# A change to a kernel

A Trainium2 kernel in raw Bass. Each change is traced through the code before it is run; then its result is given, and at the end why.

## The inputs

From the reference program:

~~~python
D_MODEL = 1024
BATCH = 1
SEQ = 256
DEPTH = 1
GLA_HEADS = 4
GLA_DK = D_MODEL // 8
GLA_DV = D_MODEL // 4
GLA_LOWRANK = 16
GLA_GATE_NORM = 16.0
GLA_CHUNK = 64
MOBA_HEADS = 8
MOBA_HD = D_MODEL // 8
MOBA_BLOCK = 256
MOBA_TOPK = 3
MOBA_Q_CHUNK = 16
ROPE_THETA = 500000.0
ROPE_DIM = MOBA_HD // 4
PEER_HEADS = 8
PEER_NKEYS = 128
PEER_N_EXPERTS = PEER_NKEYS * PEER_NKEYS
PEER_DKEY = 256
PEER_TOPK = 16
PEER_TOKEN_CHUNK = 128
DEEPNORM_ALPHA = (2.0 * DEPTH) ** 0.25
DEEPNORM_BETA = (8.0 * DEPTH) ** -0.25
LN_EPS = 1e-5
RMS_EPS = 1e-6
NEG_INF = -1e30
GLA_QK_W = GLA_HEADS * GLA_DK
GLA_V_W = GLA_HEADS * GLA_DV
MOBA_W = MOBA_HEADS * MOBA_HD
IN_SPLITS = (GLA_QK_W, GLA_QK_W, GLA_V_W, GLA_V_W, GLA_LOWRANK, MOBA_W, MOBA_W, MOBA_W, D_MODEL, D_MODEL)
IN_IS_VALUE = (False, False, True, False, False, False, False, True, False, False)
IN_WIDTH = sum(IN_SPLITS)
IN_SPLIT_POINTS = tuple(int(v) for v in np.cumsum(IN_SPLITS)[:-1])
def setup_inputs(seed: int = 0) -> dict:
    key = jax.random.key(seed)
    ks = jax.random.split(key, 16)
    f32 = jnp.float32
    def nrm(k, shape, s):
        return jax.random.normal(k, shape, f32) * s
    col_scale = jnp.concatenate([jnp.full((w,), DEEPNORM_BETA if is_v else 1.0, f32)
                                 for w, is_v in zip(IN_SPLITS, IN_IS_VALUE)])
    return {
        "x": nrm(ks[0], (BATCH, SEQ, D_MODEL), 1.0),
        "w_in": nrm(ks[1], (DEPTH, D_MODEL, IN_WIDTH), D_MODEL ** -0.5) * col_scale,
        "gla_w_decay": nrm(ks[2], (DEPTH, GLA_LOWRANK, GLA_QK_W), GLA_LOWRANK ** -0.5),
        "gla_b_decay": nrm(ks[3], (DEPTH, GLA_QK_W), 0.1),
        "gla_norm_g": 1.0 + nrm(ks[4], (DEPTH, GLA_DV), 0.02),
        "w_out": nrm(ks[5], (DEPTH, D_MODEL, D_MODEL), D_MODEL ** -0.5 * DEEPNORM_BETA),
        "ln1_g": 1.0 + nrm(ks[6], (DEPTH, D_MODEL), 0.02),
        "ln1_b": nrm(ks[7], (DEPTH, D_MODEL), 0.02),
        "peer_w_q": nrm(ks[8], (DEPTH, D_MODEL, PEER_HEADS * PEER_DKEY), D_MODEL ** -0.5),
        "peer_sub_keys": nrm(ks[9], (DEPTH, 2, PEER_NKEYS, PEER_DKEY // 2), (PEER_DKEY // 2) ** -0.5),
        "peer_u": nrm(ks[10], (DEPTH, PEER_N_EXPERTS, D_MODEL), D_MODEL ** -0.5),
        "peer_v": nrm(ks[11], (DEPTH, PEER_N_EXPERTS, D_MODEL), DEEPNORM_BETA),
        "ln2_g": 1.0 + nrm(ks[12], (DEPTH, D_MODEL), 0.02),
        "ln2_b": nrm(ks[13], (DEPTH, D_MODEL), 0.02),
    }
def setup_inputs(seed=0):
    import zlib
    import numpy as np
    out = dict(_drawn_inputs(seed))
    spreads = {}
    factors = {'gla_norm_g': 3.701, 'ln2_g': 2.89, 'ln2_b': 2.747}
    for name, (base, spread) in spreads.items():
        noise = np.random.default_rng([zlib.crc32(name.encode()), seed]).standard_normal(out[name].shape)
        drawn = base * np.exp(spread * noise) if base else spread * noise
        out[name] = __import__('jax').numpy.asarray(drawn.astype(out[name].dtype))
    for name, factor in factors.items():
        out[name] = (out[name] * factor).astype(out[name].dtype)
    return out
~~~

## The kernel

This version passes the check below. Parts that the changes do not touch are left out, as marked.

~~~python
import numpy as np
import concourse.bass as bass
from concourse import mybir
from concourse.alu_op_type import AluOpType as ALU
F32 = mybir.dt.float32
F32R = mybir.dt.float32r
BF16 = mybir.dt.bfloat16
U32 = mybir.dt.uint32
ACT = mybir.ActivationFunctionType
AX = mybir.AxisListType
P = 128
SEQ, D = 256, 1024
NT = SEQ // P
KC = D // P
W = 1024
NS = 4
AHEAD = NS - 1
# ... lines 18 to 23 left out
PH, NK, TOPK = 8, 128, 16
# ... lines 25 to 27 left out
CW = 512
# ... lines 29 to 39 left out
TILES_IN = NCHUNK * 4
TILES_OUT = D // P
TILES_Q = PH * 2
TILES_U = NK
TILES_V = NK
T_OUT = TILES_IN
T_Q = T_OUT + TILES_OUT
T_U = T_Q + TILES_Q
T_V = T_U + TILES_U
# ... lines 49 to 60 left out
BLK = 8
HOTS = 2
GB = 4
# ... lines 64 to 66 left out
class Tile:
    def __init__(self, first, i=None, per=0):
        self.first, self.i, self.per = first, i, per
        self.slot = first % NS
    def plus(self, n):
        return Tile(self.first + n, self.i, self.per)
    def number(self, add=0):
        return self.first + add if self.i is None else self.i * self.per + (self.first + add)
    def round(self, times=1, add=0):
        r = self.first // NS * times + add
        return r if self.i is None else self.i * (self.per // NS * times) + r
class Chain:
    def __init__(self, eng, sem, spare):
        self.eng, self.sem, self.spare = eng, sem, spare
# ... lines 81 to 90 left out
    def wait(self):
        if self.i is None:
            self.eng.wait_ge(self.sem, self.n)
        else:
            hold(self.eng, self.sem, self.i * self.per + self.n, self.spare)
# ... lines 96 to 101 left out
def hold(eng, sem, value, spare):
    eng.wait_ge(sem, value)
    eng.sem_inc(spare, 1)
def layer(nc, x, xT, w_lr, w_tiles_in, w_tiles_out, w_tiles_q, w_tiles_u, w_tiles_v, w_decay,
# ... lines 106 to 108 left out
    def place(name, shape, dt=F32, alias=None):
        size = int(np.prod(shape[1:])) * (2 if dt is BF16 else 4)
        offset = at[0] if alias is None else alias
        t = nc.alloc_sbuf_tensor_at(name, shape, dt, offset=offset)
        if alias is None:
            at[0] += (size + 31) // 32 * 32
        return t
    ring_at = at[0]
    raw = place("raw", [P, NS, W])
    wlo = place("wlo", [P, NS, W], F32R, alias=ring_at)
    whi = place("whi", [P, NS, W], F32R)
    act_at = at[0]
    ahi = place("ahi", [P, KC, SEQ], F32R)
    alo = place("alo", [P, KC, SEQ], F32R)
    hot_size = BLK * P * 4
    hot_i = [place(f"hot_i{b}", [P, BLK, P], alias=act_at + b * hot_size) for b in range(2)]
    hot_j = [place(f"hot_j{b}", [P, BLK, P], alias=act_at + (2 + b) * hot_size) for b in range(2)]
    xt = place("xt", [P, NT, D])
    ident = place("ident", [P, P])
    keys = place("keys", [P, 2, NK])
# ... lines 129 to 166 left out
    assert at[0] <= nc.sbuf_usable_end, at[0]
    at[0] = work_at
    H = place("H", [P, NK, SEQ])
    SC = NK - 2 * PH
    tail_at = at[0]
    sel = place("sel", [P, 3, NT * P])
# ... lines 173 to 178 stand in the diff
    hot_at = at[0]
    qs = place("qs", [P, 2, SEQ])
    s_cur = place("s_cur", [P, 2, NK])
    s_cut = place("s_cut", [P, 2, NK])
    top = place("top", [P, 2, TOPK])
    topi = place("topi", [P, 2, TOPK], U32)
# ... lines 185 to 192 left out
    raw_ij = [place(f"raw_ij{b}", [P, 2, P, BLK], BF16, alias=hot_at + b * hot_size) for b in range(HOTS)]
# ... lines 194 to 196 left out
    hhi = place("hhi", [P, NS, SEQ], F32R)
    hlo = place("hlo", [P, NS, SEQ], F32R)
# ... lines 199 to 201 left out
    ps = nc.alloc_psum_tensor("ps", [P, 8, CW], F32)
    HID = (2, 3, 4, 5)
    Y_BANKS = (4, 5, 2, 3)
    DS_BANKS = ((4, 5), (6, 7), (4, 5))
    OUTB = (6, 7, 0, 1)
    names = ("raw_full0 raw_full1 raw_full2 raw_full3 in_xT0 in_xT1 in_xT2 in_xT3 in_lr in_x in_small in_ln1 in_ln2 hi_ready "
             "lo_ready_dve lo_ready_pool tiles_used evac_act evac_dve consts act_split_hi "
             "act_split_lo lr_done lr_copied z_done z_read roped mo_tp mo_qk mo_s mo_max mo_exp "
# ... lines 210 to 216 stand in the diff
        pass
    raw_full = [S[f"raw_full{n}"] for n in range(NS)]
    in_xT = [S[f"in_xT{n}"] for n in range(NS)]
    block = nc.Block()
    block.__enter__()
    def spare_hold(e, sem, value):
        hold(e, sem, value, S["spare"])
    @block.sync
    def _(sp):
        def load(tile, src, wait=True):
            if wait:
                sp.wait_ge(S["tiles_used"], tile.number(1 - NS))
            sp.dma_start(raw[:, tile.slot, :], src).then_inc(raw_full[tile.slot], 16)
        for k in range(NS):
# ... lines 231 to 237 left out
        for first, n, src, skip in ((0, TILES_IN, w_tiles_in, 1), (T_OUT, TILES_OUT, w_tiles_out, 0),
                                    (T_Q, TILES_Q, w_tiles_q, 0), (T_U, TILES_U, w_tiles_u, 0),
                                    (T_V, TILES_V, w_tiles_v, 0)):
            with sp.Fori(skip, n // NS) as i:
                for k in range(NS):
                    load(Tile(first + k, i, NS), src[bass.ds(i * NS + k, 1), :, :].rearrange("a p n -> p (a n)"))
        for t, ready in enumerate(("out_ready0", "out_ready")):
            for half in range(2):
                cols = slice(half * CW, (half + 1) * CW)
# ... lines 247 to 250 left out
    def _(pool):
        own = Chain(pool, S["pool_own"], S["spare"])
        def split_lo(tile):
            pool.wait_ge(S["hi_ready"], tile.number(1))
            pool.tensor_tensor(wlo[:, tile.slot, DVE_COLS:], raw[:, tile.slot, DVE_COLS:],
                               whi[:, tile.slot, DVE_COLS:].bitcast(F32), ALU.subtract)\
                .then_inc(S["lo_ready_pool"], 1)
        for m in range(AHEAD):
            split_lo(Tile(m))
# ... lines 260 to 276 left out
        pool.sem_inc(S["consts"], 1)
        for m in range(4):
            split_lo(Tile(m + AHEAD))
# ... lines 280 to 282 left out
        with pool.Fori(1, LOOPED - 2) as i:
            for k in range(4):
                split_lo(Tile(k, i, 4).plus(AHEAD))
        def rope():
            pool.wait_ge(S["in_small"], 96)
            for t in range(NT):
# ... lines 289 to 293 left out
                for n, (a, b) in enumerate(((x1, c), (x2, sn), (x1, sn), (x2, c))):
                    own.step(pool.tensor_tensor(rope_t[:, n, :, :], a, b, ALU.mult))
# ... lines 296 to 298 left out
                own.step(pool.tensor_tensor(x1, rope_t[:, 0, :, :], rope_t[:, 1, :, :], ALU.subtract))
# ... lines 300 to 302 left out
        for m in range(4 * (LOOPED - 2), 4 * LOOPED):
            split_lo(Tile(m + AHEAD))
            next(stretches, None)
        pool.sem_inc(S["roped"], 1)
        def ln_bias(b, done):
            for half in range(2):
                cols = slice(half * CW, (half + 1) * CW)
                pool.tensor_tensor(xt[:, 0, cols], xt[:, 0, cols], b[:, cols], ALU.add).then_inc(S[done], 1)
        for m in range(4 * LOOPED, T_Q - AHEAD):
            split_lo(Tile(m + AHEAD))
            for t in range(NT):
                if m == TIMES_NORM[t]:
                    pool.wait_ge(S["gates_f"], 1)
                    r = proj[:, t, AT["r_a"]:AT["r_a"] + D].rearrange("p (h v) -> p h v", v=GDV)
                    pool.tensor_tensor(r, r, gnorm[:, None, :].to_broadcast([P, GH, GDV]), ALU.mult)\
                        .then_inc(S["gates_p"], 1)
                if m == TIMES_GATE_B[t]:
# ... lines 320 to 322 left out
                    pool.tensor_tensor(yb, yb, proj[:, t, AT["gate_b"]:AT["gate_b"] + D], ALU.mult)\
                        .then_inc(S["gates_p"], 1)
        for k in range(AHEAD):
            tile = Tile(T_Q + k)
            pool.wait_ge(S["hi_ready"], tile.number(1))
            pool.tensor_tensor(wlo[:, tile.slot, :], raw[:, tile.slot, :], whi[:, tile.slot, :].bitcast(F32),
                               ALU.subtract).then_inc(S["lo_ready_pool"], 1)
            if k == 0:
                pool.wait_ge(S["in_ln1"], 32)
                pool.wait_ge(S["ln_times_g"], 1)
                ln_bias(b1b, "ln_done0")
        for m in range(T_Q, T_Q + 4):
# ... lines 335 to 343 stand in the diff
                if n >= HOTS:
                    pool.wait_ge(S["g_done"], n + 1 - HOTS)
                g = gateT[:, n * BLK:n * BLK + POOL_TOKS]
            else:
                pool.wait_ge(S["hot_ready"], i * GB + (b + 1))
                spare_hold(pool, S["g_done"], i * GB + (b + 1 - HOTS))
                g = gateT[:, bass.ds(i * (GB * BLK) + b * BLK, POOL_TOKS)]
            pool.tensor_tensor(hot_j[b % HOTS][:, 0:POOL_TOKS, :],
# ... lines 352 to 365 stand in the diff
            for k in range(NS):
                split_lo(Tile(T_V + k, i, NS).plus(AHEAD))
        split_lo(Tile(T_END - 1))
        pool.wait_ge(S["in_ln2"], 32)
        pool.wait_ge(S["ln_scaled"], 2)
        own.do(pool.tensor_tensor(xt[:, 0, :], xt[:, 0, :], g2b[:, :], ALU.mult))
        ln_bias(b2b, "out_ready0")
    @block.scalar
    def _(act):
        own = Chain(act, S["act_own"], S["spare"])
        def split_hi(tile):
            act.wait_ge(raw_full[tile.slot], tile.round(16, 16))
            act.activation(whi[:, tile.slot, :], raw[:, tile.slot, :], ACT.Copy)\
                .then_inc(S["hi_ready"], 1)
        def evac(c, bank, dst, reg):
            if reg:
                spare_hold(act, S["tiles_used"], c)
            else:
                act.wait_ge(S["tiles_used"], c)
            act.activation(dst, ps[:, bank, :], ACT.Copy).then_inc(S["evac_act"], 1)
        for k in range(NS):
            act.wait_ge(in_xT[k], 16)
            act.activation(ahi[:, 2 * k:2 * k + 2, :], xraw[:, 2 * k:2 * k + 2, :], ACT.Copy)\
                .then_inc(S["act_split_hi"], 1)
            if k < AHEAD:
                split_hi(Tile(k))
        for k in range(8):
            split_hi(Tile(k + AHEAD))
            if k % 4 == 3:
                evac(k + 1, 2 * (k // 4), proj[:, 0, k // 4 * CW:(k // 4 + 1) * CW], False)
            if k == 4:
                act.wait_ge(S["lr_done"], 1)
                act.activation(lrT[:, :], ps[0:GLR, 4, 0:SEQ], ACT.Copy).then_inc(S["lr_copied"], 1)
        with act.Fori(1, LOOPED // 2) as i:
            for k in range(8):
                tile = Tile(k, i, 8)
                split_hi(tile.plus(AHEAD))
                if k % 4 == 3:
                    evac(tile.number(1), 2 * (k // 4), proj[:, 0, bass.ds((i * 2 + k // 4) * CW, CW)], True)
        act.wait_ge(S["z_read"], 1)
        z, l = gla[0][:, :, :, :], gla[1][:, :, :, :]
        own.do(act.activation(l, z, ACT.Abs))
        own.do(act.activation(l, l, ACT.Exp, scale=-1.0))
        act.activation(l, l, ACT.Ln, bias=1.0).then_inc(S["gl_l"], 1)
# ... lines 410 to 415 stand in the diff
                act.activation(proj[:, t, AT["gate_a"] + CW:AT["gate_a"] + D], ps[:, 2 + t, :], ACT.Sigmoid)\
                    .then_inc(S["gate_a_ready"], 1)
        for m in range(4 * LOOPED, T_OUT):
            c, q = divmod(m, 4)
            h = head_at("exp", m)
            if h is not None:
# ... lines 422 to 427 left out
            if h is not None:
                act.wait_ge(S["mo_tp"], h + 1)
                act.activation(qk[:, h % 2, :], ps[:, 4, :], ACT.Copy).then_inc(S["mo_qk"], 1)
            if m == SILU:
# ... lines 432 to 435 left out
                act.sem_inc(S["gates_f"], 1)
            if m == GLA_COPIES:
                act.wait_ge(S["gl_mm"], 1)
                for t in range(NT):
                    act.activation(ksT[:, t, :, :].rearrange("p h d -> p (h d)"), ps[:, 4 + t, :], ACT.Copy)\
                        .then_inc(S["gl_ks"], 1)
            if m == GATE_B:
# ... lines 443 to 446 left out
                act.sem_inc(S["gates_f"], 1)
            for t in range(NT):
                if m == GLA_SSQ[t]:
# ... lines 450 to 453 left out
                    act.sem_inc(S["gl_ssq"], 1)
                if m == GLA_SQRT[t]:
                    act.wait_ge(S["gl_var"], t + 1)
                    act.activation(rrms[:, t * GH:(t + 1) * GH], ssq[:, t * GH:(t + 1) * GH], ACT.Sqrt)\
                        .then_inc(S["gl_sqrt"], 1)
            if m == GATE_A:
                act.wait_ge(S["tiles_used"], T_OUT - 4)
                act.activation(proj[:, :, AT["gate_a"]:AT["gate_a"] + CW], ps[:, 0:2, :], ACT.Sigmoid)\
# ... lines 462 to 467 stand in the diff
            if q == 3 and c == LOOPED + 1:
                act.wait_ge(S["gl_sum"], 1)
                own.do(act.activation(gla[1][:, :, :, :], gla[0][:, :, :, :], ACT.Exp,
                                      scale=-1.0 / GATE_NORM))
                own.step(act.activation(gla[0][:, :, :, :], gla[0][:, :, :, :], ACT.Exp,
                                        scale=1.0 / GATE_NORM))
# ... lines 474 to 477 left out
                               scale=1.0 / GATE_NORM).then_inc(S["gl_exp"], 1)
        def ln_sqrt(n, t):
            act.wait_ge(S["ln_var"], NT * n + t + 1)
            act.activation(rstd[:, t:t + 1], rstd[:, t:t + 1], ACT.Sqrt).then_inc(S["ln_sqrt"], 1)
        def layer_norm(n, t):
            ln_sqrt(n, t)
# ... lines 484 to 495 stand in the diff
                y_high(2)
                y_high(3)
                own.do(act.activation(gate_warm[:, :], ident[:, 0:1], ACT.Sqrt))
            if k == TILES_OUT - AHEAD:
                layer_norm(0, 0)
            if k == TILES_OUT - 1:
                ln_sqrt(0, 1)
        for t in range(NT):
            for j in range(2):
                act.wait_ge(S["x1_tp"], 2 * t + j + 1)
                act.activation(ahi[:, 4 * j:4 * j + 4, t * P:(t + 1) * P],
                               ps[:, 2 + 2 * t + j, :].rearrange("p (k n) -> p k n", n=P), ACT.Copy)\
                    .then_inc(S["act_split_hi"], 1)
        with act.Fori(0, TILES_Q // 4) as i:
            for k in range(4):
                tile = Tile(T_Q + k, i, 4)
                split_hi(tile.plus(AHEAD))
                act.wait_ge(S["tiles_used"], tile.number(1))
                act.activation(qs[:, k % 2, :], ps[:, HID[k], 0:SEQ], ACT.Copy).then_inc(S["q_copied"], 1)
        with act.Fori(0, NT * PH - 1) as i:
            for k in range(8):
                tile = Tile(T_U + k, i, 8)
                if k > 0:
                    split_hi(tile.plus(AHEAD))
                spare_hold(act, S["tiles_used"], tile.number(1))
                act.activation(H[:, bass.ds(i * 8 + k, 1), :].rearrange("p a n -> p (a n)"),
                               ps[:, HID[k % 4], 0:SEQ], ACT.Gelu).then_inc(S["hid_used"], 1)
# ... lines 523 to 544 stand in the diff
            for k in range(POOL_TOKS, BLK):
                last = act.activation(hot_j[b % HOTS][:, k, :], raw_ij[b % HOTS][:, 1, :, k], ACT.Copy,
                                      scale=gate8[:, b % HOTS, k - POOL_TOKS:k - POOL_TOKS + 1])
            last.then_inc(S["hots_wide"], 1)
        act.wait_ge(S["selT_done"], 1)
# ... lines 550 to 555 stand in the diff
        def split_h(tile):
            n = tile.number(-T_V)
            if tile.i is None:
                if tile.first - T_V >= NS:
                    act.wait_ge(S["tiles_used"], tile.number(1 - NS))
            else:
                spare_hold(act, S["tiles_used"], tile.number(1 - NS))
# ... lines 563 to 569 stand in the diff
        for k in range(4):
            split_h(Tile(T_V + k + AHEAD))
            split_hi(Tile(T_V + k + AHEAD))
        with act.Fori(1, TILES_V // 4 - 1) as i:
            for k in range(4):
                tile = Tile(T_V + k, i, 4).plus(AHEAD)
                split_h(tile)
                split_hi(tile)
        for m in range(T_END - 4 + AHEAD, T_END):
            split_h(Tile(m))
            split_hi(Tile(m))
        own.n += SEQ // BLK
# ... lines 582 to 585 left out
    def _(dve):
        own = Chain(dve, S["dve_own"], S["spare"])
        def split_lo(tile):
            dve.wait_ge(S["hi_ready"], tile.number(1))
            dve.tensor_tensor(wlo[:, tile.slot, 0:DVE_COLS], raw[:, tile.slot, 0:DVE_COLS],
                              whi[:, tile.slot, 0:DVE_COLS].bitcast(F32), ALU.subtract)\
                .then_inc(S["lo_ready_dve"], 1)
        for k in range(NS):
            dve.wait_ge(S["act_split_hi"], k + 1)
            dve.tensor_tensor(alo[:, 2 * k:2 * k + 2, :], xraw[:, 2 * k:2 * k + 2, :],
                              ahi[:, 2 * k:2 * k + 2, :].bitcast(F32), ALU.subtract)\
                .then_inc(S["act_split_lo"], 1)
            if k < AHEAD:
                split_lo(Tile(k))
        for k in range(8):
            split_lo(Tile(k + AHEAD))
            if k % 4 == 3:
                dve.wait_ge(S["tiles_used"], k + 1)
                dve.tensor_copy(proj[:, 1, k // 4 * CW:(k // 4 + 1) * CW], ps[:, 2 * (k // 4) + 1, :])\
# ... lines 605 to 612 left out
        dve.sem_inc(S["z_read"], 1)
        with dve.Fori(1, LOOPED // 2) as i:
            for k in range(8):
                tile = Tile(k, i, 8)
                split_lo(tile.plus(AHEAD))
                if k % 4 == 3:
                    spare_hold(dve, S["tiles_used"], tile.number(1))
                    dve.tensor_copy(proj[:, 1, bass.ds((i * 2 + k // 4) * CW, CW)],
                                    ps[:, 2 * (k // 4) + 1, :]).then_inc(S["evac_dve"], 1)
        def decay_sums():
            dve.wait_ge(S["gl_l"], 1)
            own.do(dve.scalar_tensor_tensor(out=gla[1][:, :, :, :].rearrange("p h c t -> p (h c t)"),
                                            in0=gla[0][:, :, :, :].rearrange("p h c t -> p (h c t)"), scalar=0.0,
                                            in1=gla[1][:, :, :, :].rearrange("p h c t -> p (h c t)"),
                                            op0=ALU.min, op1=ALU.subtract))
            yield
            dve.wait_ge(S["consts"], 1)
            for h in range(GH):
                own.step(dve.tensor_tensor_scan(gla[2][:, h, :, :].rearrange("p c t -> p (c t)"), scan_mask[:, :],
                                                gla[1][:, h, :, :].rearrange("p c t -> p (c t)"), 0.0,
                                                ALU.mult, ALU.add))
# ... lines 634 to 638 left out
            own.step(dve.tensor_tensor(rows(gla[0][:, :, :, :]), b_all,
                                       b_all[:, :, GC // 2 - 1:GC // 2].to_broadcast([P, GH * NCH, GC]),
                                       ALU.subtract))
            own.do(dve.tensor_tensor(rows(gla[4][:, :, :, :]),
                                     b_all[:, :, GC - 1:GC].to_broadcast([P, GH * NCH, GC]), b_all,
                                     ALU.subtract))
            dve.sem_inc(S["gl_sum"], 1)
        scale = HD ** -0.5
        def normalize(h):
            dve.wait_ge(S["mo_exp"], 2 * h + 2)
            own.step(dve.reciprocal(rrow[:, h % 2, :], rowsum[:, h % 4, :]))
            dve.wait_ge(S["mo_o"], h + 1)
            own.wait()
            for t in range(NT):
                last = dve.tensor_scalar(proj[:, t, h * HD:(h + 1) * HD], ps[:, 7, t * P:(t + 1) * P],
                                         rrow[:, h % 2, t:t + 1], None, ALU.mult)
            last.then_inc(S["mo_out"], 1)
# ... lines 656 to 661 stand in the diff
            own.do(dve.tensor_tensor(z, z, proj[:, t, AT["gate_a"] + half * CW:AT["gate_a"] + (half + 1) * CW],
                                     ALU.mult))
            dve.tensor_tensor(yb, yb, z, ALU.add).then_inc(S["y_ready"], 1)
        for m in range(4 * LOOPED, T_OUT):
            c, q = divmod(m, 4)
            h = head_at("normalize", m)
            if h is not None:
                normalize(h)
            h = head_at("maxima", m)
            if h is not None:
# ... lines 672 to 675 left out
                dve.tensor_scalar(nmax[:, h % 2, :], nmax[:, h % 2, :], -scale, None, ALU.mult)\
                    .then_inc(S["mo_max"], 1)
            h = head_at("probs_copy", m)
            if h is not None:
                dve.wait_ge(S["mo_pt"], h + 1)
                dve.tensor_copy(probsT[:, h % 2, :], ps[:, 6, 0:3 * P]).then_inc(S["mo_ptc"], 1)
            for b in range(2):
                if m == GLA_QK[b]:
# ... lines 684 to 687 left out
                    for n in (0, 3):
                        dve.scalar_tensor_tensor(out=part(n), in0=ps[:, 4 + b, :], scalar=GDK ** -0.5,
                                                 in1=part(n), op0=ALU.mult, op1=ALU.mult)
                    for n in (1, 4):
                        last = dve.tensor_tensor(part(n), ps[:, 6 + b, :], part(n), ALU.mult)
# ... lines 693 to 700 left out
            if m == GLA_STATE[0]:
                dve.wait_ge(S["gl_ds"], 1)
                own.do(dve.tensor_copy(state[:, 0, :, :].rearrange("p (b h) v -> p b (h v)", b=2), ps[:, 4:6, :]))
                dve.sem_inc(S["gl_state"], 1)
            for n in range(1, NCH - 1):
                if m == GLA_STATE[n]:
                    dve.wait_ge(S["gl_ds"], n + 1)
                    for h in range(GH):
                        bank = DS_BANKS[n][h // 2]
                        own.step(dve.scalar_tensor_tensor(out=state[:, n, h, :], in0=state[:, n - 1, h, :],
                                                          scalar=elast[:, h, n:n + 1],
                                                          in1=ps[:, bank, (h % 2) * GDV:(h % 2 + 1) * GDV],
                                                          op0=ALU.mult, op1=ALU.add))
                    own.wait()
                    dve.sem_inc(S["gl_state"], 1)
            for t in range(NT):
                four = slice(t * GH, (t + 1) * GH)
                if m == GLA_VAR[t]:
                    dve.wait_ge(S["gl_ssq"], t + 1)
                    dve.tensor_scalar(ssq[:, four], ssq[:, four], 1.0 / GDV, RMS_EPS, ALU.mult, ALU.add)\
                        .then_inc(S["gl_var"], 1)
                if m == GLA_RMS[t]:
# ... lines 723 to 725 left out
                    for h in range(GH):
                        f = proj[:, t, AT["r_a"] + h * GDV:AT["r_a"] + (h + 1) * GDV]
                        own.step(dve.scalar_tensor_tensor(out=f, in0=gla_banks(t, h),
                                                          scalar=rrms[:, t * GH + h:t * GH + h + 1], in1=f,
                                                          op0=ALU.mult, op1=ALU.mult))
                    own.wait()
            if m == Y_HALF:
                dve.wait_ge(S["gates_p"], 2 * NT)
# ... lines 734 to 739 stand in the diff
            if q == 3 and c < NCHUNK - 2:
# ... lines 741 to 752 stand in the diff
        y_low(1)
        for k in range(TILES_OUT - AHEAD):
            split_lo(Tile(T_OUT + k + AHEAD))
            if k == Y_LATE - 1:
                y_low(2)
                y_low(3)
        def layer_norm(banks, n, g, b, tiles, done):
            def total(t):
                for half in range(2):
                    xs = xt[:, t, half * CW:(half + 1) * CW]
                    own.step(dve.scalar_tensor_tensor(out=xs, in0=xs, scalar=ALPHA, in1=ps[:, banks[2 * t + half], :],
                                                      op0=ALU.mult, op1=ALU.add))
                own.wait()
                for half in range(2):
                    own.step(dve.bn_stats(stats[:, t, half, :], xt[:, t, half * CW:(half + 1) * CW]))
# ... lines 768 to 771 left out
            def apply(t):
                dve.wait_ge(S["ln_sqrt"], NT * n + t + 1)
                own.do(dve.reciprocal(rstd[:, t:t + 1], rstd[:, t:t + 1]))
                halves = [slice(half * CW, (half + 1) * CW) for half in range(2)]
                for cols in halves:
                    own.step(dve.scalar_tensor_tensor(out=xt[:, t, cols], in0=xt[:, t, cols], scalar=mv[:, t, 0:1],
                                                      in1=g[:, cols], op0=ALU.subtract, op1=ALU.mult))
                own.wait()
                for cols in halves:
                    dve.scalar_tensor_tensor(out=xt[:, t, cols], in0=xt[:, t, cols], scalar=rstd[:, t:t + 1],
                                             in1=b[:, cols], op0=ALU.mult, op1=ALU.add).then_inc(S[done], 1)
            dve.wait_ge(S["half_done"], n + 1)
# ... lines 784 to 786 left out
            dve.scalar_tensor_tensor(out=shift[:, :], in0=mv[:, 0, 0:1], scalar=-1.0, in1=rstd[:, 0:1],
                                     op0=ALU.mult, op1=ALU.mult).then_inc(S["ln_shift"], 1)
            if n == 0:
                dve.wait_ge(S["ln_scaled"], 1)
                dve.tensor_tensor(xt[:, 0, :], xt[:, 0, :], g, ALU.mult).then_inc(S["ln_times_g"], 1)
            dve.wait_ge(S["tiles_used"], tiles)
            if n == 0:
                dve.sem_inc(S["lo_ready_dve"], AHEAD)
# ... lines 795 to 798 left out
        def x1_low(t):
            for j in range(2):
                dve.wait_ge(S["act_split_hi"], NS + 4 + 2 * t + j + 1)
                part = (slice(None), slice(4 * j, 4 * j + 4), slice(t * P, (t + 1) * P))
                dve.tensor_tensor(alo[part], ps[:, 2 + 2 * t + j, :].rearrange("p (k n) -> p k n", n=P),
                                  ahi[part].bitcast(F32), ALU.subtract).then_inc(S["act_split_lo"], 1)
        dve.wait_ge(S["in_x"], 16)
        dve.wait_ge(S["in_ln1"], 32)
        layer_norm(OUTB, 0, g1b[:, :], b1b[:, :], T_Q, "ln_done")
        x1_low(1)
        with dve.Fori(0, TILES_Q // 4) as i:
            for k in range(4):
                tile = Tile(T_Q + k, i, 4)
                split_lo(tile.plus(AHEAD))
                spare_hold(dve, S["sc_done"], i * 4 + (k + 1))
                dst = H[:, SC:NK, :].rearrange("p (t h) n -> p t (h n)", t=NT)
                dve.tensor_copy(dst[:, :, bass.ds(i * (4 * NK) + k * NK, NK)],
                                ps[:, k % 2, 0:2 * NK].rearrange("p (t k) -> p t k", t=NT))\
                    .then_inc(S["sc_copied"], 1)
        def routing(i):
            dve_max, dve_idx = dve.max, dve.max_index
            own.do(dve.tensor_copy(s_cur[:, :, :].rearrange("p a k -> p (a k)"),
                                   H[:, bass.ds(i + SC, 1), :].rearrange("p a n -> p (a n)")))
# ... lines 822 to 838 left out
            own.step(dve.tensor_copy(sel[:, 2, bass.ds(i * TOPK, TOPK)], best[:, :]))
# ... lines 840 to 848 left out
            for a in range(2):
                own.step(dve.tensor_tensor(hot16[:, a, :, :], hot16[:, a, :, :],
                                           topf[:, a, None, :].to_broadcast([P, TOPK, TOPK]), ALU.mult))
            own.wait()
            yield
            for a in range(2):
                own.step(dve.tensor_reduce(sel[:, a, bass.ds(i * TOPK, TOPK)], hot16[:, a, :, :], AX.X, ALU.add))
            own.wait()
            yield
        spare_hold(dve, S["sc_copied"], TILES_Q)
        with dve.Fori(0, NT * PH - 1) as i:
            own.enter(i, 28)
            steps = routing(i)
            for k in range(8):
                split_lo(Tile(T_U + k, i, 8).plus(AHEAD))
# ... lines 864 to 872 left out
        def hots(n, b, i=None):
            if i is not None:
                spare_hold(dve, S["hots_wide"], i * GB + (b + 1 - HOTS))
                spare_hold(dve, S["j_scaled"], i * GB + (b + 1 - HOTS))
            elif n >= HOTS:
                dve.wait_ge(S["hots_wide"], n + 1 - HOTS)
                dve.wait_ge(S["j_scaled"], n + 1 - HOTS)
            toks = slice(n * BLK, (n + 1) * BLK) if i is None else bass.ds(i * (GB * BLK) + b * BLK, BLK)
            dve.tensor_tensor(raw_ij[b % HOTS][:, :, :, :], iota8[:, None, :, :].to_broadcast([P, 2, P, BLK]),
                              selT[:, :, toks][:, :, None, :].to_broadcast([P, 2, P, BLK]), ALU.is_equal)\
                .then_inc(S["hot_ready"], 1)
        def into_h(n, b, i=None):
            if i is None:
# ... lines 886 to 894 stand in the diff
            split_lo(Tile(T_V - 8 + k).plus(AHEAD))
            if k < 4:
                next(steps, None)
                next(steps, None)
            if k == 3:
                for _ in steps:
                    pass
                own.do(dve.tensor_tensor(by_head(gdiff[:, :]), vals,
                                         vals[:, :, 0:1].to_broadcast([P, NT * PH, TOPK]), ALU.subtract))
                dve.sem_inc(S["r_neg"], 1)
            if k == 4:
# ... lines 906 to 908 left out
                own.do(dve.tensor_tensor(vals, by_head(gdiff[:, :]),
                                         gsum[:, :, None].to_broadcast([P, NT * PH, TOPK]), ALU.mult))
                dve.sem_inc(S["sel_done"], 1)
        dve.wait_ge(S["sel_tp"], 1)
        own.step(dve.tensor_copy(selT[:, :, :].rearrange("p a n -> p (a n)"), ps[:, 6, :]))
        own.do(dve.tensor_copy(gateT[:, :], ps[:, 7, 0:SEQ]))
        dve.sem_inc(S["selT_done"], 1)
        dve.wait_ge(S["iota8_ready"], 1)
        hots(0, 0)
        hots(1, 1)
        split_lo(Tile(T_V))
        hots(2, 2)
        split_lo(Tile(T_V + 1))
        split_lo(Tile(T_V + 2))
        def first_lo(t):
            for k in range(AHEAD):
                dve.wait_ge(S[("first_hi", "w_hi")[t]], k + 1)
                slot, tok = (T_V + k) % NS, slice(t * P, (t + 1) * P)
                dve.tensor_tensor(hlo[:, slot, tok], H[:, k, tok], hhi[:, slot, tok].bitcast(F32), ALU.subtract)\
                    .then_inc(S[("first_lo", "w_lo")[t]], 1)
        dve.wait_ge(S["hid_used"], TILES_U)
        into_h(0, 0)
        with dve.Fori(0, SEQ // BLK // GB - 1) as i:
            for b in range(GB):
                hots(b + LAG, b + LAG, i)
                into_h(b + 1, b + 1, i)
        hots(SEQ // BLK - 1, GB - 1)
        into_h(SEQ // BLK - 3, 1)
        into_h(SEQ // BLK - 2, 2)
        dve.wait_ge(S["j_scaled"], SEQ // BLK)
        dve.wait_ge(S["hots_wide"], SEQ // BLK)
        first_lo(0)
        into_h(SEQ // BLK - 1, 3)
        first_lo(1)
        def split_h(tile):
            n = tile.number(-T_V)
            if tile.i is None:
                dve.wait_ge(S["w_hi"], n + 1)
                src = H[:, n, :]
            else:
                dve.wait_ge(S["w_hi"], tile.number(1 - T_V))
                src = H[:, bass.ds(n, 1), :].rearrange("p a n -> p (a n)")
            dve.tensor_tensor(hlo[:, tile.slot, :], src, hhi[:, tile.slot, :].bitcast(F32), ALU.subtract)\
                .then_inc(S["w_lo"], 1)
        for k in range(4):
            split_h(Tile(T_V + k + AHEAD))
            split_lo(Tile(T_V + k + AHEAD))
        with dve.Fori(1, TILES_V // 4 - 1) as i:
            for k in range(4):
                tile = Tile(T_V + k, i, 4).plus(AHEAD)
                split_h(tile)
                split_lo(tile)
        for m in range(T_END - 4 + AHEAD, T_END):
            split_h(Tile(m))
            split_lo(Tile(m))
# ... lines 964 to 966 left out
    def _(pe):
# ... lines 968 to 983 left out
        for q in range(4):
            pe.wait_ge(S["act_split_lo"], q + 1)
# ... lines 986 to 1109 left out
        def turn_y(half):
            pe.wait_ge(S["y_ready"], NT * (half + 1))
            for b in (2 * half, 2 * half + 1):
# ... lines 1113 to 1117 left out
                last.then_inc(S["y_tp"], 1)
# ... lines 1119 to 1125 left out
        for k in range(TILES_OUT - TAIL):
            if k == Y_LATE:
                turn_y(1)
            pe.wait_ge(S["act_split_lo"], NS + k // 2 + 1)
            tile = Tile(T_OUT + k)
# ... lines 1131 to 1133 left out
        pe.wait_ge(S["act_split_lo"], NS + 4)
        for t in range(NT):
            for k in range(TILES_OUT - TAIL, TILES_OUT):
                tile = Tile(T_OUT + k)
# ... lines 1138 to 1141 left out
            if t == 0:
                last.then_inc(S["half_done"], 1)
# ... lines 1144 to 1149 left out
        pe.wait_ge(S["act_split_lo"], NS + 8)
        def by_tokens(tile, bank):
            tile_ready(tile)
            for k in range(KC):
                cols = slice(k * P, (k + 1) * P)
                o = ps[:, bank, 0:SEQ]
                wh, wl = whi[:, tile.slot, cols], wlo[:, tile.slot, cols]
                last = three(o, wh, wl, ahi[:, k, :], alo[:, k, :], k == 0, k == KC - 1)
            last.then_inc(S["tiles_used"], 1)
        def scores(k, i=None):
            if i is None:
# ... lines 1161 to 1170 left out
        by_tokens(Tile(T_Q), HID[0])
        for k in range(4):
            by_tokens(Tile(T_Q + k + 1), HID[(k + 1) % 4])
            scores(k)
        with pe.Fori(1, TILES_Q // 4) as i:
            for k in range(4):
                by_tokens(Tile(T_Q + k + 1, i, 4), HID[(k + 1) % 4])
# ... lines 1178 to 1180 left out
        with pe.Fori(1, TILES_U // 4 - 1) as i:
# ... lines 1182 to 1184 left out
        for m in range(T_V - 4, T_V):
            if m == T_V - 1:
                pe.wait_ge(S["sel_done"], 1)
# ... lines 1188 to 1191 left out
                last.then_inc(S["sel_tp"], 1)
            pe.wait_ge(S["hid_used"], m - T_U - 3)
            by_tokens(Tile(m), HID[m % 4])
        def gate_tables(n, b, i=None):
            if i is None:
                pe.wait_ge(S["hots_wide"], n + 1)
                pe.wait_ge(S["j_scaled"], n + 1)
            else:
# ... lines 1200 to 1205 stand in the diff
            last.then_inc(S["g_done"], 1)
        pe.wait_ge(S["selT_done"], 1)
        pe.wait_ge(S["hid_used"], TILES_U)
        for n in range(GB):
            gate_tables(n, n)
        with pe.Fori(1, SEQ // BLK // GB) as i:
            for b in range(GB):
                gate_tables(None, b, i)
        def values(tile, t, start, stop):
            tok = slice(t * P, (t + 1) * P)
            for half in range(2):
                cols = slice(half * CW, (half + 1) * CW)
                o = ps[:, 2 * t + half, :]
                hh, hl = hhi[:, tile.slot, tok], hlo[:, tile.slot, tok]
                wh, wl = whi[:, tile.slot, cols], wlo[:, tile.slot, cols]
                pe.matmul(o, hh, wh, start=start, stop=False)
                pe.matmul(o, hh, wl, start=False, stop=False)
                last = pe.matmul(o, hl, wh, start=False, stop=stop)
            return last
# ... lines 1225 to 1235 stand in the diff
            values(Tile(T_V + k), 1, k == 0, False).then_inc(S["tiles_used"], 1)
        values_ready(Tile(T_V + AHEAD))
        values(Tile(T_V + AHEAD), 0, False, False)
        values(Tile(T_V + AHEAD), 1, False, False).then_inc(S["tiles_used"], 1)
        with pe.Fori(1, TILES_V // 4 - 1) as i:
            for k in range(4):
                tile = Tile(T_V + k, i, 4)
# ... lines 1243 to 1249 left out
        for t in range(NT):
# ... lines 1251 to 1255 left out
            if t == 0:
                last.then_inc(S["half_done"], 1)
# ... lines 1258 to 1264 left out
def kernel(x, w_in, gla_w_decay, gla_b_decay, gla_norm_g, w_out, ln1_g, ln1_b,
# ... lines 1266 to 1279 left out
    arrays = {
# ... lines 1281 to 1283 left out
        "w_tiles_in": c(w.reshape(4, 2, P, NCHUNK, CW).transpose(3, 0, 2, 1, 4).reshape(TILES_IN, P, W)),
        "w_tiles_out": c(a["w_out"][0].reshape(TILES_OUT, P, W)),
        "w_tiles_q": c(a["peer_w_q"][0].reshape(KC, P, TILES_Q, P).transpose(2, 1, 0, 3).reshape(TILES_Q, P, W)),
        "w_tiles_u": c(a["peer_u"][0].reshape(NK, NK, KC, P).transpose(0, 3, 2, 1).reshape(TILES_U, P, W)),
# ... lines 1288 to 1302 left out
~~~

## The check

Each version is built for the chip and then run in the instruction-level simulator with its race detector on. The run must end, and the outputs must be finite and agree with the reference within bounds. A version can fail by a data race, a semaphore race, a deadlock, NaN or inf, wrong values, a read of memory that it has not written, or a refusal by the build. The simulator fills memory that was never written with NaN and refuses most reads of bytes that still belong to an earlier tile.

## Change 1, to the kernel above

~~~diff
--- before.py
+++ after.py
@@ -173,6 +173,7 @@
     selT = place("selT", [P, 2, SEQ], BF16)
     gateT = place("gateT", [P, SEQ])
     iota8 = place("iota8", [P, P, BLK], BF16)
+    g_copy = place("g_copy", [P, HOTS, NK])
     gate8 = place("gate8", [P, HOTS, BLK])
     gdiff = place("gdiff", [P, NT * P])
     gsum = place("gsum", [P, NT * PH])
@@ -210,7 +211,7 @@
              "mo_pt mo_ptc mo_o mo_out gl_l gl_sum gl_exp gl_tp gl_qk gl_mm gl_ks gl_att gl_ds "
              "gl_state gl_o gl_ssq gl_var gl_sqrt gates_f gates_p gate_a_ready y_ready y_tp out_done ln_var ln_shift ln_scaled ln_times_g "
              "ln_sqrt ln_half ln_pool ln_done x1_tp ln_done0 out_ready0 q_copied sc_done sc_copied hid_used r_neg r_exp "
-             "half_done sel_done sel_tp selT_done iota8_ready hot_ready j_scaled hots_wide g_done g_used first_hi first_lo w_hi w_lo v_done out_ready "
+             "half_done sel_done sel_tp selT_done iota8_ready hot_ready j_scaled hots_wide g_done g_used g_copied g_used_pool first_hi first_lo w_hi w_lo v_done out_ready "
              "stored dve_own pool_own act_own spare ").split()
     S = {n: nc.alloc_semaphore(n) for n in names}
     class s:
@@ -335,9 +336,11 @@
             split_lo(Tile(m + AHEAD))
         pool.wait_ge(S["ln_done"], 2)
         pool.tensor_copy(iota8[:, :, :], iota[:, :, None].to_broadcast([P, P, BLK])).then_inc(S["iota8_ready"], 1)
-        with pool.Fori(1, (T_V - T_Q) // NS) as i:
+        with pool.Fori(1, (T_V - T_Q) // NS - 1) as i:
             for k in range(NS):
                 split_lo(Tile(T_Q + k, i, NS).plus(AHEAD))
+        for m in range(T_V - NS, T_V - 1):
+            split_lo(Tile(m + AHEAD))
         def scale_j(n, b, i=None):
             if i is None:
                 pool.wait_ge(S["hot_ready"], n + 1)
@@ -352,14 +355,30 @@
                                raw_ij[b % HOTS][:, 1, :, 0:POOL_TOKS].rearrange("p j n -> p n j"),
                                g[:, :, None].to_broadcast([P, POOL_TOKS, P]), ALU.mult)\
                 .then_inc(S["j_scaled"], 1)
+        def into_h_pool(n, b, i=None):
+            if i is None:
+                pool.wait_ge(S["g_copied"], n + 1)
+                tok = slice((n + 1) * BLK - 1, (n + 1) * BLK)
+            else:
+                spare_hold(pool, S["g_copied"], i * GB + (n + 1))
+                tok = bass.ds(i * (GB * BLK) + ((n + 1) * BLK - 1), 1)
+            h = H[:, :, tok].rearrange("p i n -> p (n i)")
+            pool.tensor_tensor(h, h, g_copy[:, b % HOTS, :], ALU.mult).then_inc(S["g_used_pool"], 1)
         pool.wait_ge(S["selT_done"], 1)
         pool.wait_ge(S["tiles_used"], T_V)
         for n in range(GB):
             scale_j(n, n)
+            if n >= HOTS:
+                into_h_pool(n - HOTS, n)
+            if n == 1:
+                split_lo(Tile(T_V + AHEAD - 1))
         with pool.Fori(1, SEQ // BLK // GB) as i:
             for b in range(GB):
                 scale_j(None, b, i)
-        pool.wait_ge(S["g_used"], SEQ // 8)
+                into_h_pool(b - HOTS, b, i)
+        for n in range(SEQ // BLK - HOTS, SEQ // BLK):
+            into_h_pool(n, n)
+        pool.wait_ge(S["g_used"], SEQ // BLK)
         pool.dma_start(g2b[:, :], ln2_g.to_broadcast([P, D])).then_inc(S["in_ln2"], 16)
         pool.dma_start(b2b[:, :], ln2_b.to_broadcast([P, D])).then_inc(S["in_ln2"], 16)
         with pool.Fori(0, TILES_V // NS - 1) as i:
@@ -410,6 +429,10 @@
         scale = HD ** -0.5
         def gla_banks(t, h):
             return ps[:, ((6, 7), (4, 5))[t][h // 2], (h % 2) * GDV:(h % 2 + 1) * GDV]
+        def y_high(b):
+            act.wait_ge(S["y_tp"], b + 1)
+            act.activation(ahi[:, 2 * b:2 * b + 2, :].rearrange("p k n -> p (k n)"), ps[:, Y_BANKS[b], :],
+                           ACT.Copy).then_inc(S["act_split_hi"], 1)
         def gate_a_rest():
             act.wait_ge(S["tiles_used"], T_OUT)
             for t in range(NT):
@@ -462,6 +485,8 @@
                     .then_inc(S["gate_a_ready"], 1)
             if m == T_OUT - 1:
                 gate_a_rest()
+                y_high(0)
+                y_high(1)
             split_hi(Tile(m + AHEAD))
             if q == 3 and c < NCHUNK - 2:
                 evac(m + 1, 2 * (c % 2), proj[:, 0, c * CW:(c + 1) * CW], False)
@@ -484,12 +509,6 @@
             act.wait_ge(S["ln_shift"], n + 1)
             act.activation(xt[:, t, :], xt[:, t, :], ACT.Identity, bias=shift[:, :], scale=rstd[:, t:t + 1])\
                 .then_inc(S["ln_scaled"], 1)
-        def y_high(b):
-            act.wait_ge(S["y_tp"], b + 1)
-            act.activation(ahi[:, 2 * b:2 * b + 2, :].rearrange("p k n -> p (k n)"), ps[:, Y_BANKS[b], :],
-                           ACT.Copy).then_inc(S["act_split_hi"], 1)
-        y_high(0)
-        y_high(1)
         for k in range(TILES_OUT):
             split_hi(Tile(T_OUT + k + AHEAD))
             if k == Y_LATE - 1:
@@ -523,22 +542,32 @@
                 if k == 0:
                     split_hi(tile.plus(AHEAD))
         for m in range(T_V - 8, T_V):
-            split_hi(Tile(m + AHEAD))
+            if m < T_V - 1:
+                split_hi(Tile(m + AHEAD))
             act.wait_ge(S["tiles_used"], m + 1)
             act.activation(H[:, m - T_U, :], ps[:, HID[m % 4], 0:SEQ], ACT.Gelu).then_inc(S["hid_used"], 1)
             if m == T_V - 4:
                 act.wait_ge(S["r_neg"], 1)
                 act.activation(gdiff[:, :], gdiff[:, :], ACT.Exp).then_inc(S["r_exp"], 1)
+        def copy_g(b):
+            act.activation(g_copy[:, b % HOTS, :], ps[:, 2 * ((b - HOTS) % GB) + 1, CW - P:], ACT.Copy)\
+                .then_inc(S["g_copied"], 1)
         def scale_hots(n, b, i=None):
             if i is None:
                 act.wait_ge(S["hot_ready"], n + 1)
                 if n >= HOTS:
                     act.wait_ge(S["g_done"], n + 1 - HOTS)
+                if n >= 2 * HOTS:
+                    act.wait_ge(S["g_used_pool"], n + 1 - 2 * HOTS)
                 g = gateT[:, n * BLK + POOL_TOKS:(n + 1) * BLK]
             else:
                 act.wait_ge(S["hot_ready"], i * GB + (b + 1))
-                spare_hold(act, S["g_done"], i * GB + (b + 1 - HOTS))
+                act.wait_ge(S["g_done"], i * GB + (b + 1 - HOTS))
+                act.sem_inc(S["spare"], 1)
+                spare_hold(act, S["g_used_pool"], i * GB + (b + 1 - 2 * HOTS))
                 g = gateT[:, bass.ds(i * (GB * BLK) + (b * BLK + POOL_TOKS), BLK - POOL_TOKS)]
+            if i is not None or n >= HOTS:
+                copy_g(b)
             act.activation(gate8[:, b % HOTS, 0:BLK - POOL_TOKS], g, ACT.Copy).then_inc(S["act_own"], 1)
             act.activation(hot_i[b % HOTS][:, :, :], raw_ij[b % HOTS][:, 0, :, :].rearrange("p i n -> p n i"), ACT.Copy)
             act.wait_ge(S["act_own"], own.n + n + 1 if i is None else i * GB + (own.n + b + 1))
@@ -550,6 +579,8 @@
         act.wait_ge(S["tiles_used"], T_V)
         for n in range(GB):
             scale_hots(n, n)
+            if n == 1:
+                split_hi(Tile(T_V + AHEAD - 1))
         with act.Fori(1, SEQ // BLK // GB) as i:
             for b in range(GB):
                 scale_hots(None, b, i)
@@ -563,7 +594,13 @@
             src = H[:, n, :] if tile.i is None else H[:, bass.ds(n, 1), :].rearrange("p a n -> p (a n)")
             act.activation(hhi[:, tile.slot, :], src, ACT.Copy).then_inc(S["w_hi"], 1)
         for t, blocks in enumerate((SEQ // BLK // NT, SEQ // BLK)):
+            if t == 1:
+                for n in range(SEQ // BLK, SEQ // BLK + HOTS):
+                    act.wait_ge(S["g_done"], n + 1 - HOTS)
+                    act.wait_ge(S["g_used_pool"], n + 1 - 2 * HOTS)
+                    copy_g(n)
             act.wait_ge(S["g_used"], blocks)
+            act.wait_ge(S["g_used_pool"], blocks)
             for k in range(AHEAD):
                 act.activation(hhi[:, (T_V + k) % NS, t * P:(t + 1) * P], H[:, k, t * P:(t + 1) * P], ACT.Copy)\
                     .then_inc(S[("first_hi", "w_hi")[t]], 1)
@@ -656,6 +693,11 @@
         sums = decay_sums()
         def gla_banks(t, h):
             return ps[:, ((6, 7), (4, 5))[t][h // 2], (h % 2) * GDV:(h % 2 + 1) * GDV]
+        def y_low(b):
+            dve.wait_ge(S["act_split_hi"], NS + b + 1)
+            dve.tensor_tensor(alo[:, 2 * b:2 * b + 2, :].rearrange("p k n -> p (k n)"), ps[:, Y_BANKS[b], :],
+                              ahi[:, 2 * b:2 * b + 2, :].rearrange("p k n -> p (k n)").bitcast(F32),
+                              ALU.subtract).then_inc(S["act_split_lo"], 1)
         def y(t, half):
             z = proj[:, t, AT["r_a"] + half * CW:AT["r_a"] + (half + 1) * CW]
             yb = proj[:, t, half * CW:(half + 1) * CW]
@@ -734,6 +776,8 @@
                 dve.wait_ge(S["gate_a_ready"], 1)
                 for t in range(NT):
                     y(t, 0)
+            if m == T_OUT - 1:
+                y_low(0)
             split_lo(Tile(m + AHEAD))
             if c == LOOPED + 1 or c == LOOPED and q == 3:
                 next(sums, None)
@@ -741,12 +785,6 @@
                 dve.wait_ge(S["tiles_used"], m + 1)
                 dve.tensor_copy(proj[:, 1, c * CW:(c + 1) * CW], ps[:, 2 * (c % 2) + 1, :])\
                     .then_inc(S["evac_dve"], 1)
-        def y_low(b):
-            dve.wait_ge(S["act_split_hi"], NS + b + 1)
-            dve.tensor_tensor(alo[:, 2 * b:2 * b + 2, :].rearrange("p k n -> p (k n)"), ps[:, Y_BANKS[b], :],
-                              ahi[:, 2 * b:2 * b + 2, :].rearrange("p k n -> p (k n)").bitcast(F32),
-                              ALU.subtract).then_inc(S["act_split_lo"], 1)
-        y_low(0)
         for t in range(NT):
             dve.wait_ge(S["gate_a_ready"], t + 2)
             y(t, 1)
@@ -886,9 +924,9 @@
                 dve.wait_ge(S["g_done"], n + 1)
             else:
                 spare_hold(dve, S["g_done"], i * GB + (b + 1))
-            toks = slice(n * BLK, (n + 1) * BLK) if i is None else bass.ds(i * (GB * BLK) + b * BLK, BLK)
+            toks = slice(n * BLK, (n + 1) * BLK - 1) if i is None else bass.ds(i * (GB * BLK) + b * BLK, BLK - 1)
             hv = H[:, :, toks].rearrange("p i n -> p n i")
-            g = ps[:, 2 * (b % GB):2 * (b % GB) + 2, :].rearrange("p b (n i) -> p (b n) i", i=NK)
+            g = ps[:, 2 * (b % GB):2 * (b % GB) + 2, :].rearrange("p b (n i) -> p (b n) i", i=NK)[:, 0:BLK - 1, :]
             dve.tensor_tensor(hv, hv, g, ALU.mult).then_inc(S["g_used"], 1)
         steps = routing(NT * PH - 1)
         for k in range(5):
@@ -1200,6 +1238,7 @@
                 pe.wait_ge(S["hots_wide"], i * GB + (b + 1))
                 pe.wait_ge(S["j_scaled"], i * GB + (b + 1))
                 pe.wait_ge(S["g_used"], i * GB + (b + 1 - GB))
+                pe.wait_ge(S["g_copied"], i * GB + (b + 1 - GB))
             for k in range(BLK):
                 last = pe.matmul(ps[:, 2 * b + k // 4, (k % 4) * P:(k % 4 + 1) * P], hot_j[b % HOTS][:, k, :],
                                  hot_i[b % HOTS][:, k, :], start=True, stop=True)
@@ -1225,11 +1264,13 @@
         def values_ready(tile):
             pe.wait_ge(S["w_lo"], tile.number(1 - T_V))
             tile_ready(tile)
+        pe.wait_ge(S["g_copied"], SEQ // BLK - 3)
         pe.wait_ge(S["g_used"], SEQ // BLK - 3)
         for k in range(AHEAD):
             pe.wait_ge(S["first_lo"], k + 1)
             tile_ready(Tile(T_V + k))
             values(Tile(T_V + k), 0, k == 0, False)
+        pe.wait_ge(S["g_copied"], SEQ // BLK - 2)
         pe.wait_ge(S["g_used"], SEQ // BLK - 2)
         for k in range(AHEAD):
             values_ready(Tile(T_V + k))
~~~

### Trace

1. Hunks, in order.
- Buffers: `g_copy` [P, 2, 128] F32, 1024 bytes per partition, placed between `iota8` and `gate8`.
- Semaphores: `g_copied` and `g_used_pool`.
- Pool, U stage: the loop is one trip shorter, then three explicit `split_lo`; tile T_V+2 moves behind `scale_j(1)`.
- Pool, gate stage: `into_h_pool` multiplies the last token of each block of H by `g_copy`; the `g_used` wait before the ln2 DMAs stays at 32.
- ACT: `y_high` is defined earlier; `y_high(0)` and `y_high(1)` run before `split_hi(T_OUT+2)`.
- ACT: `split_hi(T_V+2)` moves behind `scale_hots(1)`; `copy_g` copies 128 columns of an odd PSUM bank.
- ACT: blocks 30 and 31 are copied before the t=1 split; `g_used_pool` waits are added.
- DVE: `y_low` is defined earlier; `y_low(0)` runs before `split_lo(T_OUT+2)`; `into_h` takes 7 tokens.
- PE: `g_copied` waits in `gate_tables` and before `values`.

2. Pool tile count. The old loop ended at tile T_V−1+3 = T_V+2. The new loop ends at T_V−5+3 = T_V−2; the explicit m = T_V−4..T_V−2 give T_V−1, T_V, T_V+1; `split_lo(Tile(T_V + AHEAD - 1))` gives T_V+2. ACT likewise stops at T_V+1 and does T_V+2 after `scale_hots(1)`. Each tile is split once and in order, so the counts match.

3. Can moving T_V+2 deadlock? DVE runs hots(0), hots(1), split_lo(T_V), hots(2), then T_V+1 and T_V+2. ACT's `scale_hots(0)` and `(1)` need only `hot_ready` 1 and 2. hots(2) needs `hots_wide` 1 and `j_scaled` 1, both available from block 0. The ring slot is free because ACT passed `tiles_used` T_V. No cycle.

4. Early y. `gate_a_rest` already waits `tiles_used` T_OUT, so PE has finished with the old `ahi` before `y_high(0)` writes it. `y_high(0)` needs `y_tp` 1, hence `y_ready` 2, from `y(t, 0)`, printed ahead of `y_low(0)` in the DVE iteration. `y_low(0)` waits `NS + 1`, which `y_high(0)` gives. The call `turn_y(0)` and the constants `Y_HALF` and `TIMES_GATE_B` are left out; printed lines show no cycle.

5. Copy indices. At n=2: `g_done` ≥ 1, bank 2*((2-2)%4)+1 = 1, columns 384:512, which is k=7 of block 0, into slot 0. Pool runs `into_h_pool(0, 2)`: `g_copied` ≥ 1, token 7, slot 0. In the loop with i=1, b=0 (block 4): bank 2*((-2)%4)+1 = 5, holding block 2; Pool waits 4+(-2+1) = 3 and takes token 32−16−1 +8 = 23 = 2*8+7. Last: `copy_g(32)` and `(33)` read banks 5 and 7, blocks 30 and 31. All match.

6. Slot reuse of `g_copy`. The copy of block n−2 replaces block n−4, and the wait is `n + 1 - 2 * HOTS` = n−3, exactly that use finished. For n=32 it is 29, block 28 used. Ordered.

7. PE overwrite. At 4i+b the bank belonged to block 4i+b−4; both `g_used` and `g_copied` are awaited at 4i+b−3. `values` t=0 writes banks 0,1 (block 28): both at 29. t=1 writes banks 2,3 (block 29): both at 30. Closed.

8. H. Pool writes tokens 8n+7, DVE 8n..8n+6, disjoint. Gelu completion reaches Pool through `hid_used` TILES_U on PE, then `g_done`, then `g_copied`. ACT reads H after `g_used` and `g_used_pool`, both at 16 or 32. The operands of Pool are SBUF, so legal there. `rearrange("p i n -> p (n i)")` merges a size-1 dim, as the tile load does.

9. Are the two readers of one bank ordered? `into_h(n)` on DVE waits `g_done` n+1 and reads `ps[:, 2b:2b+2]`, tokens 0..6: bank 2b+1 columns 0:384 included. `copy_g` on ACT waits the same `g_done` n+1 and reads bank 2b+1 columns 384:512 on all 128 partitions. For block 0: DVE waits `hid_used` and `g_done` 1; ACT waits `hot_ready` 3 and `g_done` 1. DVE does not wait for `g_copied`, and ACT's copy does not wait for `g_used` of that block. ACT's other wait, `g_used_pool` n−3 at iteration n, concerns an older block.

10. Does a side chain order them? `hots(n+3)` precedes `into_h(n+1)` on DVE and waits `hots_wide` n+2, finishing `scale_hots(n+1)`, which holds the copy of block n−1, two blocks too old. The copy of block n+1 sits in `scale_hots(n+3)`, released by `hot_ready` n+4, which is `hots(n+3)` itself, immediately before `into_h(n+1)`. The chain aligns the two readers rather than separating them. DVE reads 896 elements per partition and ACT 128, so overlap is likely.

11. Is read against read a fault? The Trainium skill's PSUM page says two engines on one bank × quadrant collide even at disjoint columns and even when both only read, with an error and mostly wrong data; it asks for guarding by bank. Printed pairs elsewhere use different banks (evacuation: even on ACT, odd on DVE) or an ordering (`y_low` behind `act_split_hi`). This pair has neither.

12. The ln2 DMA. Pool issues it after `g_used` 32, not after `g_used_pool` 32, while `into_h_pool(31)` may still read `g_copy`. From `tail_at`, `g_copy` starts at 3072+1024+1024+2048 = 7168. The placement of `g2b` and `b2b` is left out, so no fault is charged here.

13. Space grows by 1 KiB; the total cannot be formed from the printed lines.

14. Indices, counts and slots hold, and no cycle shows. The unordered ACT and DVE reads of banks 1, 3, 5 and 7 recur in every block, starting with block 0. The forecast is a PSUM bank conflict there; the doubt is whether the detector counts two reads as one.

Verdict before the run: it fails with a data race (chance of passing: 30 in 100).

### Result

The version failed with a data race.

~~~text
PsumBankConflict: PSUM bank conflict (core 0): DVE READ(ps) and the earlier Activation READ(ps) both use PSUM bank 1, partitions 0-31, and nothing orders them: the earlier instruction is Activation instruction #453 and engine DVE is only synchronized with Activation instructions through #452.
Prior Instruction I-1347 : ACT Activation wait:S[g_done]>=1 out=[dt.float32@g_copy_106_set:[[256, 128], [1, 128]]] in=[dt.float32@ps_set+896:[[4096, 128], [1, 128]], 0, 1, 0] func=ActivationFunctionType.Copy  update:S[g_copied]++1
Current Instruction I-2387 : DVE TensorTensor wait:S[g_done]>=1 out=[dt.float32@H_101_set:[[32768, 128], [1, 7], [256, 128]]] in=[dt.float32@H_101_set:[[32768, 128], [1, 7], [256, 128]], dt.float32@ps_set:[[4096, 128], [1, 896]]] op=AluOpType.mult  update:S[g_used]++1
~~~

## Trying a fix

Steps 9 to 11 found it: instruction #453 is `copy_g` for block 0, I-2387 is `into_h(0)`. Both wait `g_done` 1 and read bank 1. DVE must also await `g_copied`; `hots(n+2)` already released that copy. Step 12's unguarded DMA gets a `g_used_pool` wait.

~~~diff
--- before.py
+++ after.py
@@ -380,4 +380,5 @@
             into_h_pool(n, n)
         pool.wait_ge(S["g_used"], SEQ // BLK)
+        pool.wait_ge(S["g_used_pool"], SEQ // BLK)
         pool.dma_start(g2b[:, :], ln2_g.to_broadcast([P, D])).then_inc(S["in_ln2"], 16)
         pool.dma_start(b2b[:, :], ln2_b.to_broadcast([P, D])).then_inc(S["in_ln2"], 16)
@@ -923,6 +924,8 @@
             if i is None:
                 dve.wait_ge(S["g_done"], n + 1)
+                dve.wait_ge(S["g_copied"], n + 1)
             else:
                 spare_hold(dve, S["g_done"], i * GB + (b + 1))
+                spare_hold(dve, S["g_copied"], i * GB + (b + 1))
             toks = slice(n * BLK, (n + 1) * BLK - 1) if i is None else bass.ds(i * (GB * BLK) + b * BLK, BLK - 1)
             hv = H[:, :, toks].rearrange("p i n -> p n i")
~~~

Each `into_h(n)` now follows the copy of block n. That copy needs `g_done` n+1 and, where it waits, `g_used_pool` n-1, neither behind `into_h(n)`. Blocks 30 and 31 are copied before ACT waits for `g_used` 32, so no cycle shows at the end. No buffer is added. The risk left is a fault in the early y move or in left-out placements, hidden by the first stop. Chance of passing: 85 in 100.

The patched version passed the check.

The run confirms that `into_h(n)` behind `g_copied` n+1 passes with the Pool wait added; it was not run on a chip. "`hots(n+2)` already released that copy" fails for blocks 30 and 31, copied only in the t=1 part. The patch cures the fault. The `g_used_pool` wait was not tested alone; its need rests on left-out placements.

## Why change 1 failed

The deciding rule comes from the Trainium skill's PSUM page: two engines may not use one bank × quadrant at once, reads and disjoint columns included. Before the change DVE alone read these banks in the gate stage, after `g_done`, and PE waited for `g_used` before refilling them. That page measured ScalarE-read with VectorE-read raising `PSUM_COLLISION` and mostly returning wrong data. On a chip the fault would do harm wherever the two reads overlap.

The trace in hindsight. The forecast was right. Step 9 decided it, and step 11 supplied the rule.

One side remark is false. Step 3: "need only `hot_ready` 1 and 2". `scale_hots` also waits `act_own`, met by its own preceding activation, and `tiles_used` T_V and `selT_done` are awaited before the loop. Its conclusion stands.

Step 10's "overlap is likely" is a guess, and its order assumes that the left-out `LAG` is 3, which hots(0) to hots(2) before the loop and hots(31) after it imply. Step 4 rested on the left-out `turn_y(0)` call and constants.

The result settles step 14's doubt: two reads count.

To carry over. When a change gives part of a PSUM bank's evacuation to a second engine, check that, where both read the same quadrant, one read is ordered after the other's completion, directly or through a chain of waits: a shared wait on the producing matmul alone leaves ScalarE and VectorE free to collide, even at disjoint columns.
